# A change to a kernel

A Trainium2 kernel in raw Bass. Each change is traced through the code before it is run; then its result is given, and at the end why.

## The inputs

From the reference program:

~~~python
D_MODEL = 2048
BATCH = 1
SEQ = 256
DEPTH = 1
HEAD_DIM = 128
MOBA_HEADS = 8
MOBA_WIDTH = MOBA_HEADS * HEAD_DIM
MOBA_BLOCK = 256
MOBA_TOPK = 3
MOBA_QCHUNK = 32
DN_HEADS = 8
DN_WIDTH = DN_HEADS * HEAD_DIM
DN_CONV = 4
DN_CHUNK = 64
D_FF = 5632
FFN_CONV = 3
NORM_EPS = 1e-6
IN_SIZES = (MOBA_WIDTH, MOBA_WIDTH, MOBA_WIDTH, 3 * DN_WIDTH, DN_WIDTH, DN_HEADS, DN_HEADS, D_MODEL, D_MODEL)
IN_COLS = sum(IN_SIZES)
kernel_name = "hybrid_moba_gdn_convglu"
_drawn_inputs = setup_inputs
def setup_inputs(seed: int = 0) -> dict:
    key = jax.random.key(seed)
    ks = jax.random.split(key, 20)
    def nrm(k, shape, scale):
        return jax.random.normal(k, shape, jnp.float32) * scale
    dt = jnp.exp(jax.random.uniform(ks[8], (DEPTH, DN_HEADS), jnp.float32, np.log(1e-3), np.log(1e-1)))
    return {
        "x": nrm(ks[0], (BATCH, SEQ, D_MODEL), 1.0),
        "attn_norm": 1.0 + nrm(ks[1], (DEPTH, D_MODEL), 0.02),
        "w_in": nrm(ks[2], (DEPTH, D_MODEL, IN_COLS), D_MODEL ** -0.5),
        "moba_q_norm": 1.0 + nrm(ks[3], (DEPTH, HEAD_DIM), 0.02),
        "moba_k_norm": 1.0 + nrm(ks[4], (DEPTH, HEAD_DIM), 0.02),
        "dn_conv": nrm(ks[5], (DEPTH, DN_CONV, 3 * DN_WIDTH), DN_CONV ** -0.5),
        "dn_a_log": jnp.log(jax.random.uniform(ks[6], (DEPTH, DN_HEADS), jnp.float32, 1.0, 16.0)),
        "dn_dt_bias": dt + jnp.log(-jnp.expm1(-dt)),
        "dn_out_norm": 1.0 + nrm(ks[7], (DEPTH, HEAD_DIM), 0.02),
        "w_branch_a": nrm(ks[9], (DEPTH, MOBA_WIDTH, D_MODEL), MOBA_WIDTH ** -0.5),
        "w_branch_b": nrm(ks[10], (DEPTH, DN_WIDTH, D_MODEL), DN_WIDTH ** -0.5),
        "w_out": nrm(ks[11], (DEPTH, D_MODEL, D_MODEL), D_MODEL ** -0.5),
        "ffn_norm": 1.0 + nrm(ks[12], (DEPTH, D_MODEL), 0.02),
        "w_ffn_in": nrm(ks[13], (DEPTH, D_MODEL, 2 * D_FF), D_MODEL ** -0.5),
        "ffn_conv": nrm(ks[14], (DEPTH, FFN_CONV, D_FF), FFN_CONV ** -0.5),
        "ffn_conv_bias": nrm(ks[15], (DEPTH, D_FF), 0.01),
        "w_ffn_down": nrm(ks[16], (DEPTH, D_FF, D_MODEL), D_FF ** -0.5),
    }
def setup_inputs(seed=0):
    import zlib
    import numpy as np
    out = dict(_drawn_inputs(seed))
    spreads = {}
    factors = {'attn_norm': 4.456,
     'moba_q_norm': 8.0,
     'moba_k_norm': 8.0,
     'dn_out_norm': 7.611,
     'ffn_norm': 13.762,
     'ffn_conv_bias': 37.963}
    for name, (base, spread) in spreads.items():
        noise = np.random.default_rng([zlib.crc32(name.encode()), seed]).standard_normal(out[name].shape)
        drawn = base * np.exp(spread * noise) if base else spread * noise
        out[name] = __import__('jax').numpy.asarray(drawn.astype(out[name].dtype))
    for name, factor in factors.items():
        out[name] = (out[name] * factor).astype(out[name].dtype)
    return out
~~~

## The kernel

This version passes the check below. Parts that the changes do not touch are left out, as marked.

~~~python
from contextlib import ExitStack
import concourse.bass as bass
from concourse import mybir
P = 128
SEQ = 256
TOK = SEQ // P
D = 2048
KD = D // P
HEADS = 8
HD = 128
CHUNK = 64
NCH = SEQ // CHUNK
TAPS = 4
FF = 5632
KF = FF // P
FTAPS = 3
EPS = 1e-6
# ... lines 18 to 23 stand in the diff
T_IN2 = T_IN1 + 16
T_IN3 = T_IN2 + 12
T_MRG = T_IN3 + 16
T_OUT = T_MRG + 8
T_FFN = T_OUT + 8
T_DWN = T_FFN + 44
TURNS = T_DWN + 22
U_IN1, U_IN2, U_IN3, U_MRG, U_OUT, U_FFN, U_DWN = 0, 8, 12, 20, 28, 30, 52
C_ID, C_UP, C_SAME, C_HALF, C_LEVEL, C_CAUSAL = 0, 128, 256, 384, 640, 1408
# ... lines 33 to 39 left out
S_DT = S_ALOG + HEADS
S_CONV = S_DT + HEADS
S_FCONV = S_CONV + 3 * HEADS * TAPS
S_FBIAS = S_FCONV + KF * FTAPS
# ... lines 44 to 49 left out
def layer(nc, x, stream, w_ba, consts, small, out):
    with ExitStack() as ctx:
        def sb(name, shape, dt=F32):
            return ctx.enter_context(nc.sbuf_tensor(name, shape, dt))
        def sem(name):
            return ctx.enter_context(nc.semaphore(name))
# ... lines 56 to 62 left out
        rstat = sb("row_stat", [P, 8, TOK])
        ident = con[:, C_ID:C_ID + P]
        def at_once(groups):
            made = []
            for group in groups:
                with ExitStack() as inner:
                    made.append([inner.enter_context(nc.sbuf_tensor(n, s, d)) for n, s, d in group])
            return made
# ... lines 71 to 78 stand in the diff
        mixer.enter_context(nc.sbuf_tensor("gates_place", [P, 2 * KD, SEQ], F32))
        gcol = mixer.enter_context(nc.sbuf_tensor("gate_columns", [P, TOK, 6, HEADS], F32))
        glast = mixer.enter_context(nc.sbuf_tensor("chunk_decay", [P, NCH, HEADS], F32))
        ones = mixer.enter_context(nc.sbuf_tensor("ones", [P, P], F32))
        moba_set = [("m_sq", [P, 2, SEQ], F32), ("m_rs", [P, 2, SEQ], F32), ("m_qn", [P, SEQ], F32),
                    ("m_kn", [P, SEQ], F32), ("m_v", [P, SEQ], F32), ("m_s", [P, 3 * P], F32),
                    ("m_mx", [P, 8], F32), ("m_pt", [P, 3 * P], F32), ("m_vt", [P, TOK, P], F32),
                    ("conv_in", [P, 2, TAPS - 1 + SEQ], F32), ("conv_acc", [P, 2, SEQ], F32)]
        dn_set = [("d_sq", [P, 2, SEQ], F32), ("d_qn", [P, SEQ], F32), ("d_kn", [P, SEQ], F32),
                  ("d_v", [P, SEQ], F32), ("d_cast", [P, 2, TOK, P], F32), ("d_kb", [P, SEQ], F32),
                  ("d_e", [P, TOK, P], F32), ("d_qg", [P, SEQ], F32), ("d_lv", [P, LEVELS, TOK, P], F32),
                  ("d_tu", [P, 2, TOK, P], F32), ("d_p", [P, TOK, P], F32), ("d_vb", [P, TOK, P], F32),
                  ("d_kbg", [P, TOK, P], F32), ("d_kd", [P, TOK, P], F32), ("d_uw", [P, 2, TOK, P], F32),
                  ("d_at", [P, TOK, P], F32), ("d_vn", [P, TOK, P], F32),
                  ("d_state", [P, P], F32)]
        start_set = [("wba", [P, KD, 2 * HEADS], F32), ("wba_hi", [P, KD, 2 * HEADS], F32R),
                     ("wba_lo", [P, KD, 2 * HEADS], F32R), ("gt", [P, 6, TOK, HEADS], F32), ("ba", [P, 2, SEQ], F32)]
        m_all, d_all, s_all = at_once([moba_set, dn_set, start_set])
# ... lines 97 to 102 stand in the diff
        (scaled,), (act_s,) = at_once([[("x1_scaled", [P, TOK, D], F32)], [("hidden_split", [P, KF, 2, SEQ], F32R)]])
        sb("hidden_place", [P, KF, 2, SEQ])
        fin = sb("ffn_conv_in", [P, 2, FTAPS - 1 + SEQ])
        facc = sb("ffn_acc", [P, 2, SEQ])
        mg = z[:, :, :].rearrange("p (a c) t -> p a (c t)", c=2)
        ps = ctx.enter_context(nc.psum_tensor("ps", [P, 8, 512], F32))
        def pair(p):
# ... lines 110 to 117 left out
        ones_set = sem("ones_set")
        row_sq, row_log, row_rstd = sem("row_sq"), sem("row_log"), sem("row_rstd")
        row_scaled = [sem(f"row_scaled{t}") for t in range(TOK)]
        turned, hi_made, lo_made = sem("turned"), sem("hi_made"), sem("lo_made")
        ba_hi, ba_lo, ba_done = sem("ba_hi"), sem("ba_lo"), sem("ba_done")
        ba_half, ba_added, ba_turned = sem("ba_half"), sem("ba_added"), sem("ba_turned")
        gate_v, gate_a, gate_sums, gates_ready = sem("gate_v"), sem("gate_a"), sem("gate_sums"), sem("gates_ready")
# ... lines 125 to 131 stand in the diff
                 "g_sig g_mul g_merged g_hi merged "
                 "f_zero f_tap f_acc f_silu f_prod f_hi hidden_ready "
                 "x1_added x1_sq stat_sum y_added y_stored last_stored").split()
        sg = {n: sem(n) for n in names}
        block = ctx.enter_context(nc.Block())
        def ahead(turn, s, by):
            return turn + (s + by) // SLOTS, (s + by) % SLOTS
        def cast(act, turn, s):
            turn, s = ahead(turn, s, AHEAD_HI)
            act.wait_ge(raw_loaded[s], (turn + 1) * 16)
            act.wait_ge(slabs_used, turn * SLOTS + s + 1)
            act.activation(whi[:, s], raw[:, s], ACT.Copy).then_inc(hi_ready, 1)
# ... lines 144 to 167 left out
        def channel_group(pe, turn, p, use, xs, slots=(0, 1, 2, 3)):
# ... lines 169 to 173 left out
        def read_out(eng, p, use):
            eng.wait_ge(pair_free[p], use + 2)
        def copy_half(act, p, turn, s=SLOTS - 1):
            multiplied(act, turn, s)
            act.activation(half[:, p], pair(p)[:, :, 1, :], ACT.Copy).then_inc(half_copied[p], 1)
        def add_halves(dve, p, use, dest, without=0):
# ... lines 180 to 194 left out
        def norm_act(act, n, gain, src, dest):
            act.activation(rstat[:, 5, :], rstat[:, 4, :], ACT.Ln, scale=1.0 / D, bias=rstat[:, 7, 0:1])\
               .then_inc(row_log, 1)
            act.wait_ge(row_log, n + 1)
            act.activation(rstat[:, 6, :], rstat[:, 5, :], ACT.Exp, scale=-0.5).then_inc(row_rstd, 1)
            act.wait_ge(row_rstd, n + 1)
            for c in range(0, D, D // 2):
                act.activation(dest[:, 1, c:c + D // 2], src[:, 1, c:c + D // 2], ACT.Copy, scale=rstat[:, 6, 1:2])\
# ... lines 203 to 205 left out
            for k in range(KD):
                act.wait_ge(turned, n * KD + k + 1)
                act.activation(hs[:, k, 0, :], ps[:, k % 8, 0:SEQ], ACT.Copy,
                               scale=par[:, gain + k:gain + k + 1]).then_inc(hi_made, 1)
        def norm_dve(dve, n, gain, src, dest):
            dve.wait_ge(row_rstd, n + 1)
            for c in range(0, D, D // 2):
                dve.tensor_scalar(dest[:, 0, c:c + D // 2], src[:, 0, c:c + D // 2], rstat[:, 6, 0:1], None, ALU.mult)\
                   .then_inc(row_scaled[0], 1)
            for k in range(KD):
                dve.wait_ge(hi_made, n * KD + k + 1)
                dve.scalar_tensor_tensor(out=hs[:, k, 1, :],
                                         in0=ps[:, k % 8, 0:SEQ],
                                         scalar=par[:, gain + k:gain + k + 1], in1=hs[:, k, 0, :].bitcast(F32),
                                         op0=ALU.mult, op1=ALU.subtract).then_inc(lo_made, 1)
# ... lines 221 to 232 left out
        def _(sp):
# ... lines 234 to 241 left out
            with sp.Fori(1, TURNS) as turn:
                for s in range(SLOTS):
                    sp.wait_ge(lo_ready, turn * SLOTS + (s - SLOTS + 1))
                    sp.dma_start(raw[:, s], stream[bass.ds(turn * SLOTS + s, 1)].rearrange("o p n -> p (o n)"))\
                      .then_inc(raw_loaded[s], 16)
            sp.wait_ge(sg["y_stored"], 16 * 3 * TOK)
            sp.wait_ge(sg["last_stored"], 16 * TOK)
        @block.gpsimd
        def _(pool):
# ... lines 251 to 260 stand in the diff
                ins.then_inc(sg["d_cast_ready"], 1)
                pool.wait_ge(sg["d_exp"], h + 1)
                for t in range(TOK):
                    ins = pool.tensor_tensor(d_p[:, t, :], d_e[:, t, :], con[:, C_UP:C_UP + P], ALU.mult)
                ins.then_inc(sg["d_incl"], 1)
                pool.wait_ge(sg["d_amat"], h + 1)
                for j in range(LEVELS):
                    for t in range(TOK):
                        ins = pool.tensor_tensor(d_lv[:, j, t, :], d_vn[:, t, :],
                                                 con[:, C_LEVEL + j * P:C_LEVEL + (j + 1) * P], ALU.mult)
                    ins.then_inc(sg["d_levels"], 1)
                pool.wait_ge(sg["d_egrow"], h + 1)
                pool.tensor_tensor(d_qg[:, :], d_qg[:, :], d_qn[:, :], ALU.mult).then_inc(sg["d_qg_ready"], 1)
            pool.wait_ge(sg["g_merged"], 9)
            pool.dma_start(x1[:, :, :], x.rearrange("(t p) d -> p t d", p=P)).then_inc(x1_loaded, 16)
            for cb in range(3):
                for t in range(TOK):
                    if t == 0:
                        pool.wait_ge(sg["y_added"], cb + 1)
                    else:
                        read_out(pool, cb % 2, U_DWN + cb // 2)
# ... lines 282 to 284 left out
        def _(act):
            nc.scalar.preload_act_table_set("natural_log_exp_and_others")
            for t in range(TOK):
                act.wait_ge(x_loaded[t], 16)
                act.activation(hs[:, 4 * t:4 * t + 4, :, :].rearrange("p a b c -> p (a b c)"), xt[:, t, :], ACT.Square,
                               accum_out=rstat[:, 4, t:t + 1]).then_inc(row_sq, 1)
            act.wait_ge(row_sq, TOK + 1)
            norm_act(act, 0, S_ATTN, xt, xt)
            for n in range(AHEAD_HI):
                act.wait_ge(raw_loaded[n], 16)
                act.wait_ge(slabs_used, n + 1)
                act.activation(whi[:, n], raw[:, n], ACT.Copy).then_inc(hi_ready, 1)
            act.wait_ge(tables_loaded, 32)
            act.activation(wbah[:, :, :], wba[:, :, :], ACT.Copy).then_inc(ba_hi, 1)
            def gate_half(act):
                act.wait_ge(ba_done, 1)
                act.activation(ba[0:2 * HEADS, 1, :], ps[0:2 * HEADS, 6, SEQ:2 * SEQ], ACT.Copy).then_inc(ba_half, 1)
            def gate_exps(act):
                act.wait_ge(ba_turned, 1)
                act.activation(gt[:, 1], ps[:, 6, 0:TOK * 2 * HEADS].rearrange("p (t j) -> p t j", t=TOK)[:, :, 0:HEADS],
                               ACT.Exp, scale=-1.0).then_inc(gate_a, 1)
                act.activation(gt[:, 4, 0, :], par[:, S_ALOG:S_ALOG + HEADS], ACT.Exp).then_inc(gate_a, 1)
            def gate_abs(act):
                act.wait_ge(gate_v, 2)
                act.activation(gt[:, 3], gt[:, 2], ACT.Exp, scale=-1.0).then_inc(gate_a, 1)
            def gate_log(act):
                act.wait_ge(gate_a, 3)
                act.activation(gt[:, 2], gt[:, 3], ACT.Ln, bias=1.0).then_inc(gate_a, 1)
            def gate_decays(act):
                act.wait_ge(gate_sums, 1)
                act.activation(glast[:, :, :], ps[:, 7, 64:64 + NCH * HEADS].rearrange("p (c h) -> p c h", c=NCH),
                               ACT.Exp)
                act.activation(gcol[:, :, 2, :], ps[:, 7, 0:TOK * HEADS].rearrange("p (t h) -> p t h", t=TOK), ACT.Copy)\
                   .then_inc(gate_a, 1)
                act.activation(gt[:, 5], ps[:, 7, 0:TOK * HEADS].rearrange("p (t h) -> p t h", t=TOK), ACT.Exp)\
                   .then_inc(gate_a, 1)
            def in1_pair(act, it, between):
                for p in range(2):
                    for s in range(SLOTS):
                        cast(act, T_IN1 + it * 2 + p, s)
                        if s == 0 and p == 1:
                            copy_half(act, 0, T_IN1 + it * 2)
                        if (p, s) in between:
                            between[p, s](act)
                copy_half(act, 1, T_IN1 + it * 2 + 1)
            with act.Fori(0, 6) as it:
                in1_pair(act, it, {})
            in1_pair(act, 6, {(0, 2): gate_half, (1, 2): gate_exps})
# ... lines 333 to 344 stand in the diff
                    act.activation(m_rs[:, :, :], ps[:, 6, :].rearrange("p (a t) -> p a t", a=2), ACT.Ln,
                                   scale=1.0 / HD, bias=rstat[:, 7, 0:1]).then_inc(sg["m_log"], 1)
                    act.wait_ge(sg["m_log"], h + 1)
                    act.activation(m_rs[:, :, :], m_rs[:, :, :], ACT.Exp, scale=-0.5).then_inc(sg["m_rstd"], 1)
                if j == 1:
                    act.wait_ge(sg["m_vturned"], h + 1)
                    act.activation(m_vt[:, :, :], ps[:, 6, 0:SEQ].rearrange("p (t d) -> p t d", t=TOK), ACT.Copy)\
                       .then_inc(sg["m_vt_ready"], 1)
                    act.wait_ge(sg["m_bias"], h + 1)
                    act.activation(m_s[:, 0:P], m_s[:, 0:P], ACT.Exp, scale=SCALE, bias=m_mx[:, 2:3],
                                   accum_out=m_mx[:, 4:5])
                    act.activation(m_s[:, P:3 * P], m_s[:, P:3 * P], ACT.Exp, scale=SCALE, bias=m_mx[:, 3:4],
                                   accum_out=m_mx[:, 5:6]).then_inc(sg["m_exp"], 1)
                if j == 2:
                    act.wait_ge(sg["m_pturned"], h + 1)
                    act.activation(m_pt[:, :], ps[:, 7, 0:3 * P], ACT.Copy).then_inc(sg["m_pt_ready"], 1)
                if j == 3:
                    act.wait_ge(sg["m_out"], h + 1)
                    act.activation(ya[:, bass.ds(h, 1), 0, :].rearrange("p o t -> p (o t)"), ps[:, 6, SEQ:2 * SEQ],
                                   ACT.Copy).then_inc(sg["m_hi"], 1)
            def conv_first_tap(act, it, g):
                read_out(act, g, it + (U_IN2 if g < 2 else 0))
                for c in range(2):
# ... lines 368 to 376 stand in the diff
                        conv_first_tap(act, it, g)
# ... lines 378 to 405 stand in the diff
                act.wait_ge(sg["d_log"], h + 1)
# ... lines 407 to 412 stand in the diff
                act.wait_ge(sg["d_tok"], h + 1)
                for t in range(TOK):
                    act.activation(d_vb[:, t, :], ps[:, 6, SEQ + t * P:SEQ + (t + 1) * P], ACT.Copy,
                                   scale=gcol[:, t, 1, bass.ds(h, 1)]).then_inc(sg["d_vb_ready"], 1)
                for t in range(TOK):
                    act.activation(d_kbg[:, t, :], ps[:, 6, t * P:(t + 1) * P], ACT.Copy,
                                   scale=gcol[:, t, 3, bass.ds(h, 1)]).then_inc(sg["d_kbg_ready"], 1)
                for j in range(1, LEVELS):
                    act.wait_ge(sg["d_p_done"], h * (LEVELS - 1) + j)
                    act.activation(d_p[:, :, :], ps[:, 4, 0:SEQ].rearrange("p (t d) -> p t d", t=TOK), ACT.Copy)\
# ... lines 423 to 445 stand in the diff
                sig = mg[:, 0:2, :].rearrange("p a (b t) -> p (a b) t", t=SEQ)
                def gate(j):
                    if j == 0:
                        act.wait_ge(sg["g_merged"], g + 1)
                    act.activation(sig[:, 2 * j:2 * j + 2], gates[:, bass.ds(g * 2 + j * KD, 2), :], ACT.Sigmoid)\
                       .then_inc(sg["g_sig"], 1)
                for s in range(SLOTS):
                    cast(act, T_MRG + g, s)
# ... lines 454 to 457 left out
                    if s == 2:
                        copy_half(act, 0, T_MRG + g, 1)
                copy_half(act, 1, T_MRG + g)
                act.wait_ge(sg["merged"], g + 1)
                act.activation(hs[:, bass.ds(g * 2, 2), 0, :], mg[:, 2, :].rearrange("p (b t) -> p b t", t=SEQ), ACT.Copy)\
                   .then_inc(sg["g_hi"], 1)
            nc.scalar.preload_act_table_set("natural_log_exp_and_others")
            def new_squares(act, p, it):
                for t in range(TOK):
                    if t == 0:
                        act.wait_ge(sg["x1_added"], it * 2 + p + 1)
                    else:
                        read_out(act, p, U_OUT + it)
                    act.wait_ge(sg["x1_sq"], it * 4 + p * TOK + t + 1)
                    act.activation(half[:, 0].rearrange("p a t -> p (a t)"), x1[:, t, bass.ds(it * 1024 + p * 512, 512)],
                                   ACT.Square, accum_out=rstat[:, bass.ds(it * 2 + p, 1), t]).then_inc(sg["x1_sq"], 1)
            with act.Fori(0, 2) as it:
                for p in range(2):
                    for s in range(8):
                        cast(act, T_OUT + it * 4 + p * 2 + s // 4, s % 4)
# ... lines 478 to 482 left out
            nc.scalar.preload_act_table_set("silu_and_others")
            with act.Fori(0, 22) as g:
                for m in range(8):
                    cast(act, T_FFN + g * 2 + m // 4, m % 4)
                    if m == 4:
                        copy_half(act, 0, T_FFN + g * 2)
                        read_out(act, 0, U_FFN + g)
                        for c in range(2):
                            act.activation(facc[:, c, :], fin[:, c, 0:SEQ], ACT.Identity,
                                           scale=par[:, bass.ds(S_FCONV + (g * 2 + c) * FTAPS, 1)],
                                           bias=par[:, bass.ds(S_FBIAS + g * 2 + c, 1)]).then_inc(sg["f_tap"], 1)
                    if m == 5:
                        act.wait_ge(sg["f_acc"], (g + 1) * 4)
                        act.activation(facc[:, :, :], facc[:, :, :], ACT.Silu).then_inc(sg["f_silu"], 1)
                copy_half(act, 1, T_FFN + g * 2 + 1)
                act.wait_ge(sg["f_prod"], g + 1)
                act.activation(act_s[:, bass.ds(g * 2, 2), 0, :], facc[:, :, :], ACT.Copy).then_inc(sg["f_hi"], 1)
            with act.Fori(0, 21) as turn:
                for s in range(SLOTS):
                    cast(act, T_DWN + turn, s)
            cast(act, T_DWN + 21, 0)
            for t in range(TOK):
                if t == 0:
                    act.wait_ge(sg["y_added"], 4)
                else:
                    read_out(act, 1, U_DWN + 1)
# ... lines 509 to 511 left out
        def _(dve):
            dve.memset(rstat[:, 7, :], EPS).then_inc(row_sq, 1)
# ... lines 514 to 516 left out
            dve.sem_inc(sg["m_free"], 1)
            dve.sem_inc(sg["d_free"], 1)
            dve.sem_inc(sg["g_merged"], 1)
# ... lines 520 to 530 left out
            def gate_input(dve):
                dve.wait_ge(gate_a, 1)
                a_in = ps[:, 6, 0:TOK * 2 * HEADS].rearrange("p (t j) -> p t j", t=TOK)[:, :, HEADS:2 * HEADS]
                for t in range(TOK):
                    ins = dve.tensor_tensor(gt[:, 0, t, :], a_in[:, t, :], par[:, S_DT:S_DT + HEADS], ALU.add)
                ins.then_inc(gate_v, 1)
                dve.wait_ge(gate_v, 1)
                dve.scalar_tensor_tensor(out=gt[:, 2], in0=gt[:, 0], scalar=-1.0, in1=gt[:, 0], op0=ALU.mult,
                                         op1=ALU.max).then_inc(gate_v, 1)
            def gate_values(dve):
# ... lines 541 to 546 left out
                for t in range(TOK):
                    ins = dve.scalar_tensor_tensor(out=gcol[:, t, 0, :], in0=gt[:, 5, t, :], scalar=-1.0,
                                                   in1=gt[:, 4, 0, :], op0=ALU.mult, op1=ALU.mult)
                ins.then_inc(gate_v, 1)
            def gate_products(dve):
# ... lines 552 to 554 left out
                dve.tensor_tensor(gcol[:, :, 3, :], gt[:, 5], gcol[:, :, 1, :], ALU.mult).then_inc(gates_ready, 1)
# ... lines 556 to 564 left out
            with dve.Fori(0, 6) as it:
                in1_pair(dve, it, qkv, it, {})
            in1_pair(dve, 6, z, 0, {(0, 2): gate_add, (1, 2): gate_input})
            in1_pair(dve, 7, z, 1, {(0, 1): gate_values, (1, 2): gate_products})
            def moba_reply(dve, j, h):
                if j == 0:
                    dve.wait_ge(sg["m_rstd"], h + 1)
                    dve.scalar_tensor_tensor(out=m_qn[:, :], in0=qkv[:, bass.ds(h, 1), :].rearrange("p o t -> p (o t)"),
                                             scalar=par[:, S_QG:S_QG + 1], in1=m_rs[:, 0, :], op0=ALU.mult,
                                             op1=ALU.mult)
                    dve.scalar_tensor_tensor(out=m_kn[:, :],
                                             in0=qkv[:, bass.ds(h + HEADS, 1), :].rearrange("p o t -> p (o t)"),
                                             scalar=par[:, S_KG:S_KG + 1], in1=m_rs[:, 1, :], op0=ALU.mult,
                                             op1=ALU.mult).then_inc(sg["m_qn_ready"], 1)
                if j == 1:
# ... lines 580 to 586 left out
                    dve.tensor_scalar(m_mx[:, 2:4], m_mx[:, 0:2], -SCALE, None, ALU.mult).then_inc(sg["m_bias"], 1)
# ... lines 588 to 590 left out
                    dve.tensor_scalar(m_s[:, 0:P], m_s[:, 0:P], m_mx[:, 6:7], None, ALU.mult)
                    dve.tensor_scalar(m_s[:, P:3 * P], m_s[:, P:3 * P], m_mx[:, 7:8], None, ALU.mult)\
                       .then_inc(sg["m_prob"], 1)
                if j == 3:
                    dve.wait_ge(sg["m_hi"], h + 1)
                    dve.tensor_tensor(ya[:, bass.ds(h, 1), 1, :].rearrange("p o t -> p (o t)"), ps[:, 6, SEQ:2 * SEQ],
                                      ya[:, bass.ds(h, 1), 0, :].rearrange("p o t -> p (o t)").bitcast(F32),
                                      ALU.subtract).then_inc(sg["m_free"], 1)
            def conv(dve, it, g, p, use):
                add_halves(dve, p, use, cin[:, :, TAPS - 1:TAPS - 1 + SEQ])
                w = S_CONV + g * HEADS * TAPS
                for tap in range(1, TAPS):
                    for c in range(2):
                        if tap == 1:
                            read_out(dve, p, use)
# ... lines 606 to 609 left out
                        dest = dn[:, bass.ds(it * 2 + c, 1), g, :].rearrange("p o t -> p (o t)") if last \
                            else cacc[:, c, :]
                        ins = dve.scalar_tensor_tensor(out=dest, in0=cin[:, c, tap:tap + SEQ],
                                                       scalar=par[:, bass.ds(w + (it * 2 + c) * TAPS + tap, 1)],
                                                       in1=cacc[:, c, :], op0=ALU.mult, op1=ALU.add)
                        if not last:
                            ins.then_inc(sg["c_acc"], 1)
                ins.then_inc(sg["c_sum"], 1)
            read_out(dve, 1, U_IN2 - 1)
            dve.wait_ge(sg["c_zero"], 1)
            with dve.Fori(0, 4) as it:
                for m in range(12):
                    split(dve, T_IN2 + it * 3 + m // 4, m % 4)
                    if m in (4, 8):
                        conv(dve, it, m // 4 - 1, m // 4 - 1, it + U_IN2)
# ... lines 625 to 628 left out
            with dve.Fori(0, HEADS) as h:
                def step(m):
                    split(dve, T_IN3 + h * 2 + m // 4, m % 4)
                step(0)
                dve.wait_ge(sg["silu_done"], 1)
                dve.wait_ge(sg["d_rstd"], h + 1)
                dve.scalar_tensor_tensor(out=d_qn[:, :], in0=dn[:, bass.ds(h, 1), 0, :].rearrange("p o t -> p (o t)"),
                                         scalar=SCALE, in1=d_sq[:, 0, :], op0=ALU.mult, op1=ALU.mult)
                dve.tensor_tensor(d_kn[:, :], dn[:, bass.ds(h, 1), 1, :].rearrange("p o t -> p (o t)"), d_sq[:, 1, :],
                                  ALU.mult).then_inc(sg["d_norm"], 1)
                dve.wait_ge(sg["d_egrow"], h + 1)
                for t in range(TOK):
                    ins = dve.tensor_scalar(d_e[:, t, :], ps[:, 5, t * P:(t + 1) * P], gcol[:, t, 2, bass.ds(h, 1)], 0.0,
                                            ALU.subtract, ALU.min)
                ins.then_inc(sg["d_arg"], 1)
                dve.wait_ge(sg["d_norm"], h + 1)
                dve.tensor_tensor(d_kb[:, :], d_kn[:, :], ps[:, 5, SEQ:2 * SEQ], ALU.mult).then_inc(sg["d_kb_ready"], 1)
                step(1)
                dve.wait_ge(sg["d_prod"], h + 1)
                dve.wait_ge(sg["d_exp"], h + 1)
                dve.tensor_tensor(d_vn[:, :, :], ps[:, 7, 0:SEQ].rearrange("p (t d) -> p t d", t=TOK), d_e[:, :, :],
                                  ALU.mult).then_inc(sg["d_amat"], 1)
                dve.wait_ge(sg["d_incl"], h + 1)
                dve.tensor_tensor(d_at[:, :, :], ps[:, 7, SEQ:2 * SEQ].rearrange("p (t d) -> p t d", t=TOK),
                                  d_p[:, :, :], ALU.mult).then_inc(sg["d_attn"], 1)
                dve.wait_ge(sg["d_levels"], h * LEVELS + 1)
                for t in range(TOK):
                    ins = dve.tensor_tensor(d_tu[:, 1, t, :], ident, d_lv[:, 0, t, :], ALU.subtract)
                dve.wait_ge(sg["d_l0"], h + 1)
                for t in range(TOK):
                    ins = dve.tensor_tensor(d_tu[:, 0, t, :], ident, ps[:, 4, t * P:(t + 1) * P], ALU.subtract)
                ins.then_inc(sg["d_tu_ready"], 1)
                for j in range(1, LEVELS):
# ... lines 662 to 666 left out
                    if j in (1, 2, 4, 5):
                        step({1: 2, 2: 3, 4: 4, 5: 5}[j])
                dve.wait_ge(sg["d_kbg_ready"], (h + 1) * TOK)
                for t in range(TOK):
                    ins = dve.tensor_scalar(d_kd[:, t, :], ps[:, 6, t * P:(t + 1) * P], gcol[:, t, 4, bass.ds(h, 1)],
                                            None, ALU.mult)
                ins.then_inc(sg["d_kd_ready"], 1)
# ... lines 674 to 676 left out
                for c in range(NCH):
                    t, o = c // 2, (c % 2) * CHUNK
                    if c == 0:
                        dve.tensor_copy(d_vn[o:o + CHUNK, t, :], d_uw[o:o + CHUNK, 0, t, :]).then_inc(sg["d_vn_ready"], 1)
                    else:
                        dve.wait_ge(sg["d_ws"], h * (NCH - 1) + c)
                        dve.tensor_tensor(d_vn[o:o + CHUNK, t, :], d_uw[o:o + CHUNK, 0, t, :], ps[o:o + CHUNK, 4, 0:P],
                                          ALU.subtract).then_inc(sg["d_vn_ready"], 1)
                    dve.wait_ge(sg["d_okv"], h * NCH + c + 1)
                    if c == 0:
                        dve.tensor_copy(d_state[:, :], ps[:, 5, 0:P]).then_inc(sg["d_state_ready"], 1)
                    elif c < NCH - 1:
                        dve.scalar_tensor_tensor(out=d_state[:, :], in0=d_state[:, :],
                                                 scalar=glast[:, c, bass.ds(h, 1)], in1=ps[:, 5, 0:P], op0=ALU.mult,
                                                 op1=ALU.add).then_inc(sg["d_state_ready"], 1)
                    if c in (1, 2):
# ... lines 693 to 702 stand in the diff
                   .then_inc(sg["d_free"], 1)
                add_halves(dve, 1, U_IN3 + h, gates[:, bass.ds(h * 4 + 2, 2), :])
            with dve.Fori(0, 8) as g:
                sig = mg[:, 0:2, :].rearrange("p a (b t) -> p a b t", t=SEQ)
                prod = mg[:, 2:4, :].rearrange("p a (b t) -> p a b t", t=SEQ)
                def branch(j):
                    add_halves(dve, j, U_MRG + g, prod[:, j])
                    read_out(dve, j, U_MRG + g)
                    dve.wait_ge(sg["g_sig"], g * 2 + j + 1)
                    dve.tensor_tensor(prod[:, j], prod[:, j], sig[:, j], ALU.mult).then_inc(sg["g_mul"], 1)
# ... lines 713 to 720 left out
                dve.tensor_tensor(hs[:, bass.ds(g * 2, 2), 1, :], prod[:, 0], hs[:, bass.ds(g * 2, 2), 0, :].bitcast(F32),
                                  ALU.subtract).then_inc(sg["g_merged"], 1)
            dve.wait_ge(x1_loaded, 16)
            def residual(p, turn, s, col, done):
                multiplied(dve, turn, s)
                for t, signal in enumerate((done, pair_free[p])):
                    part = x1[:, t, bass.ds(col, 512)]
                    dve.tensor_tensor(part, part, ps[:, 2 * p + t, :], ALU.add).then_inc(signal, 1)
            with dve.Fori(0, 2) as it:
# ... lines 730 to 736 left out
            dve.reduce_sum(rstat[:, 4, :], rstat[:, 0:4, :].rearrange("p a t -> p t a"), AX_X)\
# ... lines 738 to 740 left out
            with dve.Fori(0, 22) as g:
                for m in range(8):
                    split(dve, T_FFN + g * 2 + m // 4, m % 4)
                    if m == 4:
                        add_halves(dve, 0, U_FFN + g, fin[:, :, FTAPS - 1:FTAPS - 1 + SEQ], U_FFN - U_OUT)
                        for tap in range(1, FTAPS):
                            for c in range(2):
                                if tap == 1:
                                    read_out(dve, 0, U_FFN + g)
# ... lines 750 to 752 left out
                                dve.scalar_tensor_tensor(
                                    out=facc[:, c, :], in0=fin[:, c, tap:tap + SEQ],
                                    scalar=par[:, bass.ds(S_FCONV + (g * 2 + c) * FTAPS + tap, 1)],
                                    in1=facc[:, c, :], op0=ALU.mult, op1=ALU.add).then_inc(sg["f_acc"], 1)
                fup = fin[:, :, FTAPS - 1:FTAPS - 1 + SEQ]
                add_halves(dve, 1, U_FFN + g, fup, U_FFN - U_OUT)
                read_out(dve, 1, U_FFN + g)
                dve.wait_ge(sg["f_silu"], g + 1)
                dve.tensor_tensor(facc[:, :, :], facc[:, :, :], fup, ALU.mult).then_inc(sg["f_prod"], 1)
# ... lines 762 to 775 left out
        def _(pe):
# ... lines 777 to 781 left out
            with pe.Fori(0, 6) as it:
# ... lines 783 to 811 left out
                pe.matmul(ps[:, 7, 32 + t * HEADS:32 + (t + 1) * HEADS], same, g_t, start=True, stop=True)
                for o in range(2):
                    c = 2 * t + o
                    mm = pe.matmul(ps[:, 7, 64 + c * HEADS:64 + (c + 1) * HEADS],
                                   con[:, C_HALF + o * P:C_HALF + (o + 1) * P], g_t, start=True, stop=True)
            mm.then_inc(gate_sums, 1)
            in1_group(pe, 7, 1)
            def moba_step(pe, j, h):
                if j == 0:
                    pe.wait_ge(sg["m_squares"], h + 1)
                    pe.matmul(ps[:, 6, :], ones[:, :], m_sq[:, :, :].rearrange("p a t -> p (a t)"), start=True,
                              stop=True).then_inc(sg["m_ssq"], 1)
                if j == 1:
                    pe.wait_ge(sg["m_qn_ready"], h + 1)
                    pe.matmul(ps[:, 7, 0:P], m_qn[:, 0:P], m_kn[:, 0:P], start=True, stop=True)
                    pe.matmul(ps[:, 7, P:3 * P], m_qn[:, P:2 * P], m_kn[:, :], start=True, stop=True)\
                      .then_inc(sg["m_scores"], 1)
                    pe.wait_ge(sg["m_v_ready"], h + 1)
                    for t in range(TOK):
                        mm = pe.transpose(ps[:, 6, t * P:(t + 1) * P], m_v[:, t * P:(t + 1) * P], ident)
# ... lines 832 to 845 left out
            with pe.Fori(0, 4) as it:
                for i in range(48):
                    if i % 6 == 0:
                        moba_step(pe, i // 6 % 4, it * 2 + i // 24)
                    g = i // 16
                    channel_unit(pe, T_IN2 + it * 3 + g, i // 4 % 4, i % 4, g, it + (U_IN2 if g < 2 else 0), hs, i % 16,
                                 i % 16 == 0, i % 16 == 15)
            pe.wait_ge(pair_free[2], 5)
# ... lines 854 to 860 stand in the diff
                def both(out, lhs, rhs, col=0):
                    for t in range(TOK):
                        mm = pe.matmul(ps[:, out, col + t * P:col + (t + 1) * P], lhs(t), rhs(t), start=True, stop=True)
                    return mm
                pe.wait_ge(sg["d_squares"], h + 1)
                pe.matmul(ps[:, 4, :], ones[:, :], d_sq[:, :, :].rearrange("p a t -> p (a t)"), start=True, stop=True)\
                  .then_inc(sg["d_ssq"], 1)
                fill(0)
                pe.wait_ge(sg["d_cast_ready"], h + 1)
                both(5, lambda t: d_cast[:, 0, t, :], lambda t: up)
                both(5, lambda t: d_cast[:, 1, t, :], lambda t: ident, SEQ).then_inc(sg["d_rows"], 1)
                fill(1)
                pe.wait_ge(sg["d_norm"], h + 1)
                pe.wait_ge(sg["d_v_ready"], h + 1)
# ... lines 875 to 877 left out
                mm.then_inc(sg["d_tok"], 1)
                fill(2)
                pe.wait_ge(sg["d_kb_ready"], h + 1)
                both(7, lambda t: d_kn[:, t * P:(t + 1) * P], lambda t: d_kb[:, t * P:(t + 1) * P])
                both(7, lambda t: d_kn[:, t * P:(t + 1) * P], lambda t: d_qn[:, t * P:(t + 1) * P], SEQ)\
                    .then_inc(sg["d_prod"], 1)
# ... lines 884 to 905 left out
                both(7, lambda t: d_kbg[:, t, :], lambda t: d_tu[:, 1, t, :], SEQ).then_inc(sg["d_uw"], 1)
# ... lines 907 to 910 left out
                for c in range(NCH):
                    t, o = c // 2, (c % 2) * CHUNK
                    if c > 0:
                        pe.wait_ge(sg["d_state_ready"], h * (NCH - 1) + c)
                        pe.matmul(ps[o:o + CHUNK, 4, 0:P], d_uw[:, 1, t, o:o + CHUNK], d_state[:, :], start=True,
# ... lines 916 to 920 left out
                        pe.matmul(dst, d_state[:, :], d_qg[:, c * CHUNK:(c + 1) * CHUNK], start=True, stop=False)
                    mm = pe.matmul(dst, d_vn[o:o + CHUNK, t, :], d_at[o:o + CHUNK, t, o:o + CHUNK], start=c == 0,
                                   stop=True)
                    if c < NCH - 1:
                        mm = pe.matmul(ps[:, 5, 0:P], d_kd[o:o + CHUNK, t, :], d_vn[o:o + CHUNK, t, :], start=True,
                                       stop=True)
                    mm.then_inc(sg["d_okv"], 1)
                    fill(16 + 2 * c)
                pe.wait_ge(sg["d_osq"], h + 1)
                pe.matmul(ps[:, 7, 0:SEQ], ones[:, :], d_sq[:, 0, :], start=True, stop=True).then_inc(sg["d_ossq"], 1)
                fill(23)
            pe.wait_ge(sg["d_free"], HEADS + 1)
# ... lines 933 to 942 stand in the diff
            with pe.Fori(0, 22) as g:
                channel_group(pe, T_FFN + g * 2, 0, U_FFN + g, hs)
                channel_group(pe, T_FFN + g * 2 + 1, 1, U_FFN + g, hs)
            pe.wait_ge(sg["hidden_ready"], 22)
            with pe.Fori(0, 2) as it:
                for n in range(44):
# ... lines 949 to 970 left out
def kernel(**inputs):
# ... lines 972 to 976 left out
    heads = HEADS * HD
# ... lines 978 to 983 left out
    dn = in_slabs[2].reshape(3, 4, 4, P, SLAB).transpose(1, 0, 2, 3, 4)
    branch = np.stack([_slabs(a["w_branch_a"][0], 4, 256), _slabs(a["w_branch_b"][0], 4, 256)], axis=1)
    gate, up = _slabs(w_ffn[:, :FF], 4, 256), _slabs(w_ffn[:, FF:], 4, 256)
    stream = np.concatenate([in_slabs[0].reshape(flat), in_slabs[1].reshape(flat), dn.reshape(flat),
# ... lines 988 to 1010 left out
~~~

## The check

Each version is built for the chip and then run in the instruction-level simulator with its race detector on. The run must end, and the outputs must be finite and agree with the reference within bounds. A version can fail by a data race, a semaphore race, a deadlock, NaN or inf, wrong values, a read of memory that it has not written, or a refusal by the build. The simulator fills memory that was never written with NaN and refuses most reads of bytes that still belong to an earlier tile.

## Change 1, to the kernel above

~~~diff
--- before.py
+++ after.py
@@ -18,6 +18,7 @@
 SCALE = HD ** -0.5
 SLOTS = 4
 SLAB = 1024
+FILL = (0, 2, 1, 3, 1, 1, 2, 1, 2, 1, 2, 1, 2, 1, 2, 3, 1, 1, 1, 1, 1, 1, 1, 0)
 LEVELS = 6
 AHEAD_HI, AHEAD_LO = 3, 2
 T_IN1 = 0
@@ -71,8 +72,8 @@
         mixer = ExitStack()
         z = mixer.enter_context(nc.sbuf_tensor("z", [P, HEADS, SEQ], F32))
         ya = mixer.enter_context(nc.sbuf_tensor("y_moba", [P, HEADS, 2, SEQ], F32R))
-        (dn,), (yb,) = at_once([[("dn_qkv", [P, HEADS, 3, SEQ], F32)], [("y_dn", [P, HEADS, 3, SEQ], F32R)]])
-        mixer.enter_context(nc.sbuf_tensor("dn_place", [P, HEADS, 3, SEQ], F32))
+        (dn,), (yb,) = at_once([[("dn_qkv", [P, HEADS + 1, 3, SEQ], F32)], [("y_dn", [P, HEADS, 3, SEQ], F32R)]])
+        mixer.enter_context(nc.sbuf_tensor("dn_place", [P, HEADS + 1, 3, SEQ], F32))
         (xt,), (qkv,), (gates,) = at_once([[("x_tokens", [P, TOK, D], F32)],
                                            [("moba_qkv", [P, 3 * HEADS, SEQ], F32)],
                                            [("gates", [P, 2 * KD, SEQ], F32)]])
@@ -97,6 +98,7 @@
         m_sq, m_rs, m_qn, m_kn, m_v, m_s, m_mx, m_pt, m_vt, cin, cacc = m_all
         (d_sq, d_qn, d_kn, d_v, d_cast, d_kb, d_e, d_qg, d_lv, d_tu, d_p, d_vb, d_kbg, d_kd, d_uw, d_at, d_vn,
          d_state) = d_all
+        d_on = d_uw[:, :, :, :].rearrange("p a t d -> p a (t d)")
         wba, wbah, wbal, gt, ba = s_all
         mixer.close()
         x1 = sb("residual", [P, TOK, D])
@@ -125,7 +127,7 @@
         names = ("m_free m_squares m_ssq m_log m_rstd m_qn_ready m_v_ready m_scores m_vturned m_masked m_max m_bias "
                  "m_exp m_rinv m_prob m_pturned m_pt_ready m_vt_ready m_out m_hi m_head_done "
                  "c_zero c_tap c_acc c_sum silu_done "
-                 "d_free d_squares d_ssq d_log d_rstd d_cast_ready d_v_ready d_norm d_rows d_tok d_kb_ready d_prod "
+                 "d_pad d_free d_squares d_ssq d_log d_rstd d_cast_ready d_v_ready d_norm d_rows d_tok d_kb_ready d_prod "
                  "d_arg d_exp d_egrow d_qg_ready d_incl d_amat d_attn d_levels d_vb_ready d_kbg_ready d_kd_ready "
                  "d_u1 d_l0 d_tu_ready d_p_done d_p_ready d_tu_done d_uw d_u_ready "
                  "d_ws d_vn_ready d_okv d_state_ready d_osq d_ossq d_olog d_orstd d_on d_y d_yhi d_head_done "
@@ -251,10 +253,10 @@
             pool.memset(ones[:, :], 1.0).then_inc(ones_set, 1)
             pool.wait_ge(gates_ready, 2)
             pool.memset(cin[:, :, 0:TAPS - 1], 0.0).then_inc(sg["c_zero"], 1)
+            pool.memset(dn[:, HEADS, :, :], 0.0).then_inc(sg["d_pad"], 1)
             pool.wait_ge(sg["m_free"], HEADS + 1)
             pool.wait_ge(sg["c_sum"], 12)
             with pool.Fori(0, HEADS) as h:
-                pool.wait_ge(sg["d_free"], h + 1)
                 for j in range(2):
                     for t in range(TOK):
                         ins = pool.tensor_copy(d_cast[:, j, t, :], gcol[:, t, j, bass.ds(h, 1)].to_broadcast([P, P]))
@@ -333,12 +335,12 @@
             in1_pair(act, 7, {(0, 0): gate_abs, (0, 1): gate_log, (1, 2): gate_decays})
             act.wait_ge(gate_v, 5)
             act.activation(gcol[:, :, 4, :], gt[:, 0], ACT.Exp).then_inc(gates_ready, 1)
+            def moba_squares(act, h):
+                act.activation(m_sq[:, 0, :], qkv[:, bass.ds(h, 1), :].rearrange("p o t -> p (o t)"), ACT.Square)
+                act.activation(m_sq[:, 1, :], qkv[:, bass.ds(h + HEADS, 1), :].rearrange("p o t -> p (o t)"),
+                               ACT.Square).then_inc(sg["m_squares"], 1)
             def moba_reply(act, j, h):
                 if j == 0:
-                    act.wait_ge(sg["m_free"], h + 1)
-                    act.activation(m_sq[:, 0, :], qkv[:, bass.ds(h, 1), :].rearrange("p o t -> p (o t)"), ACT.Square)
-                    act.activation(m_sq[:, 1, :], qkv[:, bass.ds(h + HEADS, 1), :].rearrange("p o t -> p (o t)"),
-                                   ACT.Square).then_inc(sg["m_squares"], 1)
                     act.activation(m_v[:, :], qkv[:, bass.ds(h + 2 * HEADS, 1), :].rearrange("p o t -> p (o t)"),
                                    ACT.Copy).then_inc(sg["m_v_ready"], 1)
                     act.wait_ge(sg["m_ssq"], h + 1)
@@ -368,9 +370,19 @@
                     w = S_CONV + g * HEADS * TAPS
                     act.activation(cacc[:, c, :], cin[:, c, 0:SEQ], ACT.Copy,
                                    scale=par[:, bass.ds(w + (it * 2 + c) * TAPS, 1)]).then_inc(sg["c_tap"], 1)
+            read_out(act, 1, U_IN2 - 1)
+            moba_squares(act, 0)
             with act.Fori(0, 4) as it:
                 for m in range(12):
                     cast(act, T_IN2 + it * 3 + m // 4, m % 4)
+                    if m == 10:
+                        act.wait_ge(sg["c_sum"], it * 3 + 2)
+                        nc.scalar.preload_act_table_set("silu_and_others")
+                        part = dn[:, bass.ds(it * 2, 2), 0:2, :]
+                        act.activation(part, part, ACT.Silu)
+                        part = z[:, bass.ds(it * 2, 2), :]
+                        act.activation(part, part, ACT.Silu)
+                        nc.scalar.preload_act_table_set("natural_log_exp_and_others")
                     if m in (4, 8):
                         g = m // 4 - 1
                         copy_half(act, g, T_IN2 + it * 3 + g)
@@ -378,28 +390,27 @@
                     for j in range(8):
                         if 6 * j // 4 == m:
                             moba_reply(act, j % 4, it * 2 + j // 4)
+                            if j % 4 == 2:
+                                moba_squares(act, it * 2 + j // 4 + 1)
                 copy_half(act, 2, T_IN2 + it * 3 + 2)
                 conv_first_tap(act, it, 2)
-            for q in range(4):
-                if q == 0:
-                    act.wait_ge(sg["c_sum"], 12)
-                    act.wait_ge(sg["m_free"], HEADS + 1)
-                part = dn[:, 2 * q:2 * q + 2]
-                act.activation(part, part, ACT.Silu)
-                part = z[:, 2 * q:2 * q + 2]
-                ins = act.activation(part, part, ACT.Silu)
-            ins.then_inc(sg["silu_done"], 1)
+            act.wait_ge(sg["c_sum"], 12)
+            nc.scalar.preload_act_table_set("silu_and_others")
+            act.activation(dn[:, 0:HEADS, 2, :], dn[:, 0:HEADS, 2, :], ACT.Silu).then_inc(sg["silu_done"], 1)
             act.wait_ge(sg["silu_done"], 1)
+            act.wait_ge(sg["m_free"], HEADS + 1)
+            act.wait_ge(sg["m_squares"], HEADS + 1)
             nc.scalar.preload_act_table_set("natural_log_exp_and_others")
-            with act.Fori(0, HEADS) as h:
-                def step(m):
-                    cast(act, T_IN3 + h * 2 + m // 4, m % 4)
-                step(0)
-                act.wait_ge(sg["d_free"], h + 1)
+            def head_input(act, h):
                 act.activation(d_sq[:, :, :], dn[:, bass.ds(h, 1), 0:2, :].rearrange("p o a t -> p (o a) t"), ACT.Square)\
                    .then_inc(sg["d_squares"], 1)
                 act.activation(d_v[:, :], dn[:, bass.ds(h, 1), 2, :].rearrange("p o t -> p (o t)"), ACT.Copy)\
                    .then_inc(sg["d_v_ready"], 1)
+            act.wait_ge(sg["d_pad"], 1)
+            head_input(act, 0)
+            with act.Fori(0, HEADS) as h:
+                def step(m):
+                    cast(act, T_IN3 + h * 2 + m // 4, m % 4)
                 act.wait_ge(sg["d_ssq"], h + 1)
                 act.activation(d_sq[:, :, :], ps[:, 4, :].rearrange("p (a t) -> p a t", a=2), ACT.Ln,
                                bias=rstat[:, 7, 0:1]).then_inc(sg["d_log"], 1)
@@ -407,6 +418,7 @@
                 act.activation(d_sq[:, :, :], d_sq[:, :, :], ACT.Exp, scale=-0.5).then_inc(sg["d_rstd"], 1)
                 act.wait_ge(sg["d_rows"], h + 1)
                 act.activation(d_qg[:, :], ps[:, 5, 0:SEQ], ACT.Exp).then_inc(sg["d_egrow"], 1)
+                step(0)
                 act.wait_ge(sg["d_arg"], h + 1)
                 act.activation(d_e[:, :, :], d_e[:, :, :], ACT.Exp).then_inc(sg["d_exp"], 1)
                 step(1)
@@ -423,23 +435,23 @@
                        .then_inc(sg["d_p_ready"], 1)
                     if j in (1, 2, 4, 5):
                         step({1: 2, 2: 3, 4: 4, 5: 5}[j])
-                copy_half(act, 0, T_IN3 + h * 2)
+                    if j == 4:
+                        copy_half(act, 0, T_IN3 + h * 2)
+                act.wait_ge(sg["d_free"], h + 1)
                 act.wait_ge(sg["d_uw"], h + 1)
                 act.activation(d_uw[:, :, :, :], ps[:, 7, :].rearrange("p (a t d) -> p a t d", a=2, t=TOK), ACT.Copy)\
                    .then_inc(sg["d_u_ready"], 1)
                 step(6)
+                head_input(act, h + 1)
                 step(7)
                 act.wait_ge(sg["d_okv"], h * NCH + NCH)
-                act.activation(d_sq[:, 0, :], ps[:, 6, 0:SEQ], ACT.Square).then_inc(sg["d_osq"], 1)
+                act.activation(d_on[:, 0, :], ps[:, 6, 0:SEQ], ACT.Square).then_inc(sg["d_osq"], 1)
                 act.wait_ge(sg["d_ossq"], h + 1)
-                act.activation(d_sq[:, 1, :], ps[:, 7, 0:SEQ], ACT.Ln, scale=1.0 / HD, bias=rstat[:, 7, 0:1])\
+                act.activation(d_on[:, 1, :], ps[:, 7, 0:SEQ], ACT.Ln, scale=1.0 / HD, bias=rstat[:, 7, 0:1])\
                    .then_inc(sg["d_olog"], 1)
                 act.wait_ge(sg["d_olog"], h + 1)
-                act.activation(d_sq[:, 1, :], d_sq[:, 1, :], ACT.Exp, scale=-0.5).then_inc(sg["d_orstd"], 1)
-                act.wait_ge(sg["d_y"], h + 1)
+                act.activation(d_on[:, 1, :], d_on[:, 1, :], ACT.Exp, scale=-0.5).then_inc(sg["d_orstd"], 1)
                 copy_half(act, 1, T_IN3 + h * 2 + 1)
-                act.activation(yb[:, bass.ds(h, 1), 0, :].rearrange("p o t -> p (o t)"), d_kb[:, :], ACT.Copy)\
-                   .then_inc(sg["d_yhi"], 1)
             read_out(act, 1, U_MRG - 1)
             nc.scalar.preload_act_table_set("sigmoid_and_others")
             with act.Fori(0, 8) as g:
@@ -693,10 +705,13 @@
                         step(5 + c)
                 dve.wait_ge(sg["d_orstd"], h + 1)
                 dve.scalar_tensor_tensor(out=d_kn[:, :], in0=ps[:, 6, 0:SEQ], scalar=par[:, S_OG:S_OG + 1],
-                                         in1=d_sq[:, 1, :], op0=ALU.mult, op1=ALU.mult).then_inc(sg["d_on"], 1)
+                                         in1=d_on[:, 1, :], op0=ALU.mult, op1=ALU.mult).then_inc(sg["d_on"], 1)
                 dve.wait_ge(sg["d_on"], h + 1)
                 dve.tensor_tensor(d_kb[:, :], d_kn[:, :], z[:, bass.ds(h, 1), :].rearrange("p o t -> p (o t)"), ALU.mult)\
                    .then_inc(sg["d_y"], 1)
+                dve.wait_ge(sg["d_y"], h + 1)
+                dve.tensor_copy(yb[:, bass.ds(h, 1), 0, :].rearrange("p o t -> p (o t)"), d_kb[:, :])\
+                   .then_inc(sg["d_yhi"], 1)
                 dve.wait_ge(sg["d_yhi"], h + 1)
                 dve.tensor_tensor(yb[:, bass.ds(h, 1), 1, :].rearrange("p o t -> p (o t)"), d_kb[:, :],
                                   yb[:, bass.ds(h, 1), 0, :].rearrange("p o t -> p (o t)").bitcast(F32), ALU.subtract)\
@@ -854,7 +869,7 @@
             pe.wait_ge(sg["m_free"], HEADS + 1)
             with pe.Fori(0, HEADS) as h:
                 def fill(step):
-                    for i in range(step * 4 // 3, (step + 1) * 4 // 3):
+                    for i in range(sum(FILL[:step]), sum(FILL[:step + 1])):
                         g = i // 16
                         channel_unit(pe, T_IN3 + h * 2 + g, i // 4 % 4, i % 4, g, U_IN3 + h, hs, i % 16, i % 16 == 0,
                                      i % 16 == 15)
@@ -933,10 +948,12 @@
             with pe.Fori(0, 8) as g:
                 channel_group(pe, T_MRG + g, 0, U_MRG + g, ya, (0, 1))
                 channel_group(pe, T_MRG + g, 1, U_MRG + g, yb, (2, 3))
-            pe.wait_ge(sg["g_merged"], 9)
+            pe.wait_ge(sg["g_merged"], 8)
             with pe.Fori(0, 2) as it:
                 for p in range(2):
                     for s in range(8):
+                        if p == 0 and s == 7:
+                            pe.wait_ge(sg["g_merged"], 9)
                         token_slab(pe, T_OUT + it * 4 + p * 2 + s // 4, s % 4, p, U_OUT + it, hs, 2 * s, s == 0, s == 7)
             norm_pe(pe, 1, scaled)
             pe.wait_ge(lo_made, 2 * KD)
~~~

### Trace

1. Hunks in order.
   - `FILL`: a table that sets how many PE units each fill issues.
   - `dn` grows to 9 heads (3 KiB per partition), and so does its place. `d_on` is a view of `d_uw`. `d_pad` is a new semaphore.
   - Pool: zeroes `dn[:, HEADS]` and loses its `d_free` wait.
   - ACT, MoBA: squares move to `moba_squares`, one head ahead, and the `m_free` wait goes. SiLU moves partly into the loop at `m == 10`.
   - ACT, DeltaNet: `head_input` runs one head ahead, `d_free` moves to before the `d_uw` copy, and the output statistic uses `d_on`.
   - DVE: reads `d_on` and makes the high half of `yb`.
   - PE: fill ranges, and the `g_merged` wait is split into 8 and then 9.

2. `FILL` has 24 entries. Running sums are 0, 2, 3, 6, 7, 8, 10, 11, 13, 14, 16, 17, 19, 20, 22, 25, 26, 27, 28, 29, 30, 31, 32, 32. The total is 32, two groups of 16, as `step * 4 // 3` gave at step 24. All units are issued once if steps 0 to 23 are all called. Some calls are in omitted lines, but the step numbers are unchanged.

3. The pad. Does `head_input(act, h + 1)` at h = 7 read unwritten bytes? It reads `dn[:, 8]`. Pool writes that with `d_pad`, and ACT does `act.wait_ge(sg["d_pad"], 1)` before the first call. `yb` has 8 heads and cannot reach head 8. For h < 7, DVE writes `yb[h]` over `dn[h]` while ACT reads `dn[h + 1]`, which is disjoint. Closed.

4. In-loop SiLU. At `it = 0`, `m == 10` waits `c_sum` 2, so groups 0 and 1 of heads 0 and 1 are convolved. At `it = 3` it waits 11. DVE's conv for group 1 sits at m = 8, and ACT gives `copy_half` and the first tap at m = 8, before its own wait, so no cycle appears. Group 2 gets its SiLU after `c_sum` 12. `z` was written by DVE before those convs, so `c_sum` covers it too.

5. MoBA squares: which waits went with the removed block? `act.wait_ge(sg["m_free"], h + 1)` stood before the squares, so `m_squares` at h + 1 told PE that DVE had finished head h − 1. Now `moba_squares(act, 0)` runs before the loop, and head h + 1's squares are issued right after reply `j == 2` of head h. The index at the end is head 8: `qkv[8]` and `qkv[16]`, inside 24. `m_sq` itself is safe: reply 2 has waited `m_pturned`, which follows PE's read of `m_sq`.

6. Is PSUM bank 6 still protected? PE step 0 is printed whole: `pe.wait_ge(sg["m_squares"], h + 1)` and then `pe.matmul(ps[:, 6, :], ones...)`, which writes all 512 columns. Head h's output is read from `ps[:, 6, SEQ:2 * SEQ]` by ACT (`m_hi`) and then by DVE, whose subtract increments `m_free`.
   - Trip it = 0, head 0: PE does step 2 at i = 12, step 3 at i = 18 and step 0 of head 1 at i = 24.
   - ACT by `6 * j // 4 == m`: j = 2 at m = 3, then at once `moba_squares(act, 1)`, which brings `m_squares` to 2. j = 3 is at m = 4, after the cast, `copy_half` and the first taps.
   - PE's wait for `m_squares` 2 is therefore met before ACT has issued the `m_hi` read, and before DVE's read that waits on `m_hi`.

7. Does another wait hold PE between i = 18 and i = 24? Units 18 to 23 use slabs 4 and 5 (`i // 4`). Slab 5's low half is split by DVE two ahead, at m = 3. Its high half is cast by ACT three ahead, at m = 2. Both come before the m = 4 replies, so `hi_ready` and `lo_ready` carry no order from the reads. A pair restarts only at i = 0, 16 and 32, so the start of a pair supplies no wait at 24. The body of `channel_unit` is omitted. The only printed PE wait on `m_free` is `HEADS + 1`, after the loop. The final stretch of `moba_step` is also omitted, but it comes after the printed `j == 0` branch and belongs to later replies.
   - Middle trip, heads 3 to 4: step 3 is at i = 42 and step 0 is at i = 0 of the next trip, before its `channel_unit`. It needs `m_squares` 5, issued at ACT m = 9, while reply 3 is at m = 10, behind the new SiLU and two table loads. The gap is wider here.
   - Last handover, head 6 to 7: the same as step 6.
   - The separate copy `m_squares` = 9 has no PE reader.

8. The consequence: PE's write of bank 6 is unordered with ACT's and DVE's reads of the same columns. The Trainium skill's PSUM page says two engines on one bank and quadrant at once raise a collision, and that the hardware does not arbitrate. Six units may often delay PE long enough, but a delay is not an order.

9. DeltaNet run-ahead. `head_input(h + 1)` writes `d_sq` after `d_uw`, which follows DVE's normalisations. PE writes bank 4 only after its own chunk loop, whose last `d_vn_ready` wait covers DVE's bank 4 read. Bank 6 is rewritten by `d_tok` after `d_norm`, which DVE issues after reading the output there. The next `d_uw` copy waits `d_free`, so `d_on` is safe. `d_cast` is rewritten by Pool only after the previous head's `d_amat`. These close.

10. Merge. `g_merged` starts at 1, so 8 means groups 0 to 6 are done. Slabs s = 0 to 6 use `hs` rows 2s and 2s + 1, and s = 7 waits for 9. Closed. The high half of `yb` waits `d_y`, and the subtract waits `d_yhi`.

11. Ranking. The one fault the printed lines show is the lost `m_free` order on bank 6 between PE's next-head sum of squares and the output reads by ACT and DVE. It would be met in MoBA at head 0 to 1, or on the wider gap to head 2. The forecast is a data race. The residual doubt is the omitted `channel_unit` and late `moba_step` lines.

Verdict before the run: it fails with a data race (chance of passing: 27 in 100).

### Result

The version failed with a data race.

~~~text
PsumBankConflict: PSUM bank conflict (core 0): PE WRITE(ps) and the earlier Activation READ(ps) both use PSUM bank 6, partitions 0-31, and nothing orders them: the earlier instruction is Activation instruction #135 and engine PE is only synchronized with Activation instructions through #130.
Prior Instruction I-509 : ACT Activation out=[dt.float32r@y_moba_set:R[Activation_tmp_507][[4096, 128], [1, 256]]] in=[dt.float32@ps_set+3328:[[4096, 128], [1, 256]], 0, 1, 0] func=ActivationFunctionType.Copy  update:S[m_hi]++1
Current Instruction I-3401 :  PE Matmult wait:S[m_squares]>=R[PE_tmp_3398] out=[dt.float32@ps_set+3072:[[4096, 128], [1, 512]]] in=[dt.float32@m_sq_set:[[512, 128], [1, 512]], dt.float32@ones_set:[[128, 128], [1, 128]]] start_tensor_calc=True stop_tensor_calc=True tile_size=(128, 128) tile_position=(0, 0)  update:S[m_ssq]++1
~~~

## Trying a fix

Steps 5 to 7 found it: PE's `m_squares` matmul (I-3401) is unordered with ACT's `m_hi` read (I-509), #135 against #130. PE must wait on `m_free`, keeping squares early. Step 9 missed another slip: PE's `d_ossq` matmul still reads `d_sq`, though output squares moved to `d_on`.

~~~diff
--- before.py
+++ after.py
@@ -834,4 +834,5 @@
             def moba_step(pe, j, h):
                 if j == 0:
+                    pe.wait_ge(sg["m_free"], h + 1)
                     pe.wait_ge(sg["m_squares"], h + 1)
                     pe.matmul(ps[:, 6, :], ones[:, :], m_sq[:, :, :].rearrange("p a t -> p (a t)"), start=True,
@@ -943,5 +944,5 @@
                     fill(16 + 2 * c)
                 pe.wait_ge(sg["d_osq"], h + 1)
-                pe.matmul(ps[:, 7, 0:SEQ], ones[:, :], d_sq[:, 0, :], start=True, stop=True).then_inc(sg["d_ossq"], 1)
+                pe.matmul(ps[:, 7, 0:SEQ], ones[:, :], d_on[:, 0, :], start=True, stop=True).then_inc(sg["d_ossq"], 1)
                 fill(23)
             pe.wait_ge(sg["d_free"], HEADS + 1)
~~~

`m_free` starts at 1, and DVE raises it after waiting on `m_hi`, so h + 1 puts both readers of the previous head before PE's write. PE waited for the same event through ACT before, so a new cycle is unlikely. Reading `d_on` after `d_osq` restores the output norm, and the next `d_uw` copy waits on `d_free`. The remaining risk is the new `FILL` order against left-out waits. Chance of passing: 82 in 100.

The patched version passed the check.

The pass confirms that the race is gone. It cures the fault: PE's step 0 waits for both earlier reads, while ACT's squares stay one head ahead. What is given up is PE's early start of step 0, which was the race itself. The `d_on` hunk follows from the printed lines, but no run tested it alone, and the patched version was not run on a chip. The left-out waits behind `FILL` caused no failure here.

## Why change 1 failed

The rule is the Trainium skill's PSUM page: accesses by two engines to one bank and quadrant must be ordered, whatever the columns, for the hardware does not arbitrate. Before the change, ACT's `m_free` wait ahead of the squares gave `m_squares` that force. A chip would be harmed whenever the write and a read overlap: `PSUM_COLLISION` and corrupt reads (not run).

The second slip has its own rule: a wait orders a read but does not choose its buffer. `d_osq` announces `d_on[:, 0, :]`, and before the change the squares it announced were in `d_sq[:, 0, :]`.

The trace in hindsight. The forecast was right. Step 6 decided it, and its unit and reply numbers recount correctly.

Step 9's "These close" is false, and its "so `d_on` is safe" speaks of the buffer's reuse alone: the step did not ask whether PE's sum reads `d_on`. In the failing version PE's sum takes the next head's squares, which `head_input(act, h + 1)` has put in `d_sq`. Wrong values are likely there, but no run had that slip alone.

Step 11's "The one fault the printed lines show" is therefore false: there are two.

Steps 7 and 11 left open whether `channel_unit` or the hidden part of `moba_step` orders the accesses; the message settles that they do not. Step 9's bank 4 argument about the last `d_vn_ready` wait rested on left-out lines; the patched version passed with those lines as they are.

To carry over. When a producer is moved a head ahead and loses a wait, list every consumer that relied on its semaphore to carry that wait, PSUM bank reuse included. When a buffer is renamed, check the readers on every engine, also in lines the diff does not touch.
